# A change to a kernel

A Trainium2 kernel in raw Bass. Each change is traced through the code before it is run; then its result is given, and at the end why.

## The inputs

From the reference program:

~~~python
D_MODEL = 2048
BATCH = 1
SEQ = 512
DEPTH = 1
DEC_BATCH = 8
DEC_SEQ = 1
PAST_LEN = 512
PAGE_SIZE = 128
ATTN_HEADS = 8
ATTN_HEAD_DIM = 128
IDX_HEADS = 16
IDX_HEAD_DIM = 64
TOPK_MAX = 256
Q_BLOCK = 128
RET_HEADS = 8
RET_DK = 128
RET_DV = 128
RET_CHUNK = 128
ROPE_BASE = 10000.0
D_FF = 4 * D_MODEL
EPS = 1e-6
MIX_WIDTH = ATTN_HEADS * ATTN_HEAD_DIM + RET_HEADS * RET_DV
PROJ_SPLITS = (ATTN_HEADS * ATTN_HEAD_DIM, ATTN_HEAD_DIM, ATTN_HEAD_DIM,
               IDX_HEADS * IDX_HEAD_DIM, IDX_HEAD_DIM, IDX_HEADS,
               RET_HEADS * RET_DK, RET_HEADS * RET_DK, RET_HEADS * RET_DV, RET_HEADS * RET_DV)
PROJ_WIDTH = sum(PROJ_SPLITS)
kernel_name = 'dsa_retention_parallel_hybrid_step'
_drawn_inputs = setup_inputs
def setup_inputs(seed: int = 0) -> dict:
    key = jax.random.key(seed)
    ks = jax.random.split(key, 17)
    n_pages = PAST_LEN // PAGE_SIZE
    used = DEC_BATCH * n_pages
    n_pool = used + max(1, used // 4)
    f32 = jnp.float32
    gamma = 1.0 - jnp.exp2(-5.0 - jnp.arange(RET_HEADS, dtype=f32))
    ret_std = jnp.sqrt(1.0 / (1.0 - gamma ** 2)) * (RET_DK ** -0.5)
    page_table = jax.random.permutation(ks[6], n_pool)[:used].reshape(DEC_BATCH, n_pages).astype(jnp.int32)
    return {
        'x_prompt': jax.random.normal(ks[0], (BATCH, SEQ, D_MODEL), f32),
        'x_sample': jax.random.normal(ks[1], (DEC_BATCH, DEC_SEQ, D_MODEL), f32),
        'cache_k': jax.random.normal(ks[2], (n_pool, PAGE_SIZE, ATTN_HEAD_DIM), f32),
        'cache_v': jax.random.normal(ks[3], (n_pool, PAGE_SIZE, ATTN_HEAD_DIM), f32),
        'cache_idx_k': jax.random.normal(ks[4], (n_pool, PAGE_SIZE, IDX_HEAD_DIM), f32),
        'state_ret': jax.random.normal(ks[5], (DEC_BATCH, RET_HEADS, RET_DK, RET_DV), f32) * ret_std[None, :, None, None],
        'page_table': page_table,
        'norm1_g': 1.0 + 0.02 * jax.random.normal(ks[7], (D_MODEL,), f32),
        'w_in': jax.random.normal(ks[8], (D_MODEL, PROJ_WIDTH), f32) * (D_MODEL ** -0.5),
        'idx_k_norm_g': 1.0 + 0.02 * jax.random.normal(ks[9], (IDX_HEAD_DIM,), f32),
        'idx_k_norm_b': 0.02 * jax.random.normal(ks[10], (IDX_HEAD_DIM,), f32),
        'w_out': jax.random.normal(ks[11], (MIX_WIDTH, D_MODEL), f32) * (MIX_WIDTH ** -0.5),
        'norm2_g': 1.0 + 0.02 * jax.random.normal(ks[12], (D_MODEL,), f32),
        'w_up': jax.random.normal(ks[13], (D_MODEL, D_FF), f32) * (D_MODEL ** -0.5),
        'w_down': jax.random.normal(ks[14], (D_FF, D_MODEL), f32) * (D_FF ** -0.5),
        'final_norm_g': 1.0 + 0.02 * jax.random.normal(ks[15], (D_MODEL,), f32),
    }
def setup_inputs(seed=0):
    import zlib
    import numpy as np
    out = dict(_drawn_inputs(seed))
    spreads = {}
    factors = {'norm2_g': 3.364, 'final_norm_g': 2.733}
    for name, (base, spread) in spreads.items():
        noise = np.random.default_rng([zlib.crc32(name.encode()), seed]).standard_normal(out[name].shape)
        drawn = base * np.exp(spread * noise) if base else spread * noise
        out[name] = __import__('jax').numpy.asarray(drawn.astype(out[name].dtype))
    for name, factor in factors.items():
        out[name] = (out[name] * factor).astype(out[name].dtype)
    return out
~~~

## The kernel

This version passes the check below. Parts that the changes do not touch are left out, as marked.

~~~python
from contextlib import ExitStack, contextmanager
import concourse.bass as bass
from concourse import mybir
P = 128
D = 2048
KT = D // P
NP_, NS = 512, 8
T = NP_ + NS
HT = T // 2
QB = NP_ // P
NH = 8
IH, ID = 16, 64
TOPK = 128
PAGES = 4
CL = PAGES * P
CW = CL + 2
# ... lines 17 to 19 left out
EPS = 1e-6
MASKED = -1e30
TAKEN = -3.0e38
OFF_QA, OFF_KA, OFF_VA, OFF_QI = 0, 1024, 1152, 1280
OFF_KI, OFF_QR, OFF_KR, OFF_VR, OFF_GR = 2304, 2384, 3408, 4432, 5456
KIWI = ID + IH
RING = 4
TILE_QI, TILE_QA, TILE_VA, TILE_HEAD, TILE_OUT, TILE_MLP = 2, 10, 18, 19, 51, 67
TAKEN0 = 2
UNITS = 2 * TILE_MLP + NCHUNK * (2 * CH + KT)
LAST_TILE, LAST_UNIT = TILE_MLP + 24 * (NCHUNK - 1), UNITS - 2 * CH - KT
# ... lines 31 to 35 left out
X = mybir.AxisListType.X
def unit_of(tile):
    return 2 * tile
class Chain:
    def __init__(self, eng, sem):
        self.eng, self.sem, self.n, self.at = eng, sem, 0, 0
    def __call__(self, ins):
# ... lines 43 to 48 stand in the diff
        with self.eng.Fori(0, count) as i:
            self.at, self.n = at + i * per, n
            yield i
            assert self.n - n == per, f"{self.n - n} steps in a round, not {per}"
        self.at, self.n = at, n + count * per
def build(nc, x_prompt, x_sample, cache_k, cache_v, cache_idx_k, state_ret, page_table, norm1_g, w_in,
          idx_k_norm_g, idx_k_norm_b, w_out, norm2_g, w_up, w_down, final_norm_g, shapes_const, rotary, decay,
          y_p, y_s, k_p, v_p, ik_p, rs_p, k_s, v_s, ik_s, rs_s):
    ctx = ExitStack()
    with ctx:
        BASE = 16512
        def at(name, offset, shape, dt=F32):
            return nc.alloc_sbuf_tensor_at(name, shape, dt, offset=BASE + offset)
        def sem(name):
            return ctx.enter_context(nc.semaphore(name))
        a_hi = at("a_hi", 0, [P, KT, T], F32R)
# ... lines 65 to 72 left out
        x_in = at("x_in", M0, [P, QB, D])
        kpages = at("kpages", M0, [P, NS * PAGES, P])
        vpages = at("vpages", M0 + 16640, [P, NS * PAGES, P])
        R0 = 140800
        xr = at("xr", R0, [P, KT, T])
        qi = at("qi", R0, [P, 8, T])
        qa = at("qa", R0 + 16640, [P, NH, T])
        ipages = at("ipages", R0 + 16640, [P, NS * PAGES, ID])
# ... lines 81 to 99 left out
        for name, shape, dt, nbytes in (
                ("const", [P, 368], F32, 1472), ("ones", [P, P], F32, 512), ("gcol", [P, 48], F32, 192),
                ("rb", [P, T], F32, 2080), ("kt", [P, T], F32, 2080), ("vtok", [P, QB, P], F32, 2048),
                ("vs", [NS, P], F32, 512), ("kit", [P, T], F32, 2080), ("wi", [P, 5, IH], F32, 320),
                ("am", [P, QB - 1, NP_], BF16, 3072), ("st", [P, 96], F32, 384), ("pt_i", [1, 32], I32, 128)):
# ... lines 105 to 108 left out
        const, ones, gcol, rb, kt, vtok, vs, kit, wi, am, st, pt_i = small.values()
        assert o <= 188960
        kit_o = at("kit_o", 174080 + AM_OFFSET, [P, NP_])
        cs = at("cs", 188960, [P, 2, T])
        H0 = 193120
        xs_in = at("xs_in", H0, [NS, D])
        graw = at("graw", H0 + 8192, [48, P])
        lng = at("lng", H0 + 8704, [P, 2, ID])
        rdiag = at("rdiag", H0 + 11296, [P, 5, P])
# ... lines 118 to 120 left out
        kiwi = at("kiwi", H0 + 11296, [KIWI, T])
# ... lines 122 to 124 left out
        score = at("score", H0, [P, QB - 1, NP_])
        score_s = at("score_s", H0 + 6144, [NS, CW])
# ... lines 127 to 150 left out
        ident, cmask = const[:, 0:P], const[:, P:2 * P]
        zeta, gamma = const[:, 256:288].rearrange("p (k h) -> p k h", h=NH), const[:, 288:296]
        expand, fold = const[0:NS, 296:360], const[0:64, 360:368]
        g1, g2, gf = gcol[:, 0:16], gcol[:, 16:32], gcol[:, 32:48]
        G = ctx.enter_context(nc.psum_tensor("product", [P, 4, 512], F32))
        B = ctx.enter_context(nc.psum_tensor("banks", [P, 4, 512], F32))
        def pair(p, rows=P):
            return G[0:rows, 2 * p:2 * p + 2, 0:HT]
        def halves(x):
            return x.rearrange("p (a b) -> p a b", a=2)
        def one(i):
            return bass.ds(i, 1)
        def row(x, i):
            return x[:, one(i), :].rearrange("p o n -> p (o n)")
        QOFF = [0, 128, 384, 768]
        KOFF = [0, 512, 896, 1152]
        xt_dram = nc.dram_tensor("x_transposed", (P, KT * T), F32).ap()
        s_raw = [sem(f"weights_loaded_{u}") for u in range(2)]
# ... lines 169 to 179 stand in the diff
        (s_pi, s_pk, s_pv, s_qis, s_st, s_sk, s_ss, s_sr, s_sw, s_scs, s_ams, s_qam, s_at, s_ak, s_aq, s_ax,
         s_nms, s_exps, s_ps, s_dg, s_apt, s_so) = (
            sem(n) for n in (
                "ipages_loaded", "kpages_loaded", "vpages_loaded", "sample_iq", "ipages_turned", "sample_ik",
                "sample_dots", "sample_relu", "sample_weighed", "sample_scores", "sample_mask", "sample_q",
                "kpages_turned", "sample_k", "sample_qk", "mask_spread", "sample_max", "sample_exp", "sample_p",
                "own_diag", "sample_p_turned", "sample_o"))
        (s_qc, s_swap, s_rq, s_rk, s_xp, s_xd, s_nm, s_exp, s_pn, s_dh, s_rs, s_rst, s_rso, s_rv, s_vbd, s_sq,
         s_th, s_hs, s_head) = (
            sem(n) for n in (
# ... lines 190 to 193 left out
        (s_t1h, s_t1p, s_t1, s_xb, s_n2, s_n2m, s_n2v, s_n2s, s_rb2, s_t2h, s_t2, s_b, s_nf, s_nfm, s_nfv, s_nfs, s_yt,
         s_yx, s_ye, s_out, s_rn, s_chain) = (
            sem(n) for n in (
# ... lines 197 to 199 left out
        s_fin = [sem("rows_scaled_vector"), sem("rows_scaled_scalar")]
        block = ctx.enter_context(nc.Block())
        @block.sync
        def _(sp):
            def load_unit(slot, n, src, cols=P):
                if not isinstance(n, int) or n >= 2:
                    sp.wait_ge(s_lo, n - 1)
# ... lines 207 to 235 stand in the diff
            load_unit(0, unit_of(TILE_VA), rows(w_in, 0, OFF_VA))
            load_unit(1, unit_of(TILE_VA) + 1, rows(w_in, 1, OFF_VA))
            with sp.Fori(0, NH) as i:
                for u in range(8):
                    off = (OFF_VR, OFF_QR, OFF_KR, OFF_GR)[u // 2]
                    load_unit(u % 2, unit_of(TILE_HEAD) + 8 * i + u, rows(w_in, u % 2, off + P * i))
                    if u == 4:
                        sp.wait_ge(s_head, i + 1)
                        sp.dma_start(dh[:, :], decay[one(i), :, :].rearrange("a p n -> (a p) n")).then_inc(s_dh, 16)
                        sp.wait_ge(s_rso, 16 * i + 16)
                        sp.dma_start(rs[:, :, :], state_ret[:, one(i), :, :].rearrange("b a d e -> d (b a) e")
                                     ).then_inc(s_rs, 16)
            with sp.Fori(0, KT // 2) as i:
# ... lines 249 to 259 left out
            sp.wait_ge(s_kvo, 64)
            sp.wait_ge(s_rst, 16 * NH + 16)
            sp.wait_ge(s_rso, 16 * NH + 16)
            for n, (s, count, tb, half) in enumerate(PIECES):
                sp.wait_ge(s_fin[s], count)
                cols = slice(half * D // 2, (half + 1) * D // 2)
                sp.dma_start(y_p[0, tb * P:(tb + 1) * P, cols], out_t[:, tb, cols]).then_inc(s_out, 16)
            sp.wait_ge(s_fin[1], ACT_PIECES + 1)
            sp.dma_start(y_s.rearrange("b o d -> (b o) d"), out_s[:, :]).then_inc(s_out, 16)
            sp.wait_ge(s_out, 16 * (2 * QB + 1))
        @block.gpsimd
        def _(pool):
# ... lines 272 to 278 left out
            def low_units(first, last):
                with pool.Fori(0, (last - first) // RING) as i:
                    for u in range(RING):
                        slot, raw = (first + u) % RING, u % 2
                        pool.wait_ge(s_hi, first + 4 * i + u + 1)
                        pool.wait_ge(s_raw[raw], 16 * (2 * i + (first + u) // 2 + 1))
# ... lines 285 to 293 left out
        def _(pe):
            def unit(n, slot, hi, lo, out, first, last, k0=0, cols=P, ready=None, ready_at=0):
                pe.wait_ge(s_lo, n + 1)
                for k in range(8):
                    if ready is not None:
                        if ready is s_t1:
                            pe.wait_ge(*((s_t1p, k0 + k + 1) if k0 + k < NH else (s_t1, k0 + k + 1 - NH)))
                        else:
                            pe.wait_ge(ready, ready_at + k0 + k + 1)
# ... lines 303 to 308 left out
            def tile(m, m_static, n, base_unit, cols=P, ready=None, between=None):
                out = pair(m_static % 2)[0:cols]
                if m_static >= 2:
                    pe.wait_ge(s_evac, m - 1)
                a = unit(n, base_unit % RING, a_hi, a_lo, out, True, False, 0, cols, ready)
                a.then_inc(s_used, 1)
                if between:
                    between()
                b = unit(n + 1, (base_unit + 1) % RING, a_hi, a_lo, out, False, True, 8, cols, ready)
                b.then_inc(s_used, 1)
            def turn(out, x, n):
                return nc.tensor.transpose(out, x, ident[0:n, 0:n])
# ... lines 321 to 345 stand in the diff
                    last = turn(B[:, b, tb * rows_:(tb + 1) * rows_], src[:, tb * P:(tb + 1) * P], rows_)
                last.then_inc(s_y, 1)
                turn(B[0:NS, b + 1, 0:rows_], src[:, NP_:T], rows_).then_inc(s_y, 1)
            def turn_kiwi():
                pe.wait_ge(s_rbd, 1)
                turn_tokens(1, kiwi, KIWI, 1, 0)
            def turn_index_keys():
                pe.wait_ge(s_ln, 1)
                pe.wait_ge(s_yd, 4)
                for tb in range(QB):
                    last = turn(B[:, 0, tb * P:(tb + 1) * P], ki_dup[:, tb, :], P)
                last.then_inc(s_kit, 1)
                turn(B[:, 1, 0:NS], ki_dup[0:NS, 4, :], NS)
# ... lines 359 to 367 stand in the diff
                         unit_of(TILE_QI + 2 + u))
            qi_tile(6)
# ... lines 370 to 377 stand in the diff
                        pe.wait_ge(s_evac, TILE_QA)
                    mm(B[:, j % 4, 0:P * (b + 1)], qi[:, h // 2, b * P:(b + 1) * P],
                       (kit, kit_o)[h % 2][:, 0:P * (b + 1)]).then_inc(s_is, 1)
                    j += 1
            pe.wait_ge(s_pi, 16 * NS * PAGES)
            pe.wait_ge(s_qis, 1)
            for step in range(NS + 2):
                if step < NS:
                    if step >= 2:
                        pe.wait_ge(s_sk, step - 1)
                    for g in range(0, PAGES, 2):
                        last = turn(G[:, step % 2, g // 2 * P:(g // 2 + 1) * P],
                                    ipages[:, PAGES * step + g:PAGES * step + g + 2, :].rearrange("p a d -> p (a d)"), P)
# ... lines 391 to 406 left out
            pe.wait_ge(s_pk, 16 * NS * PAGES)
# ... lines 408 to 429 left out
            def turn_sample_probs():
# ... lines 431 to 435 left out
                mm(B[0:NS, 1, 0:64], fold, diag_s[:, :]).then_inc(s_apt, 1)
            tile(TILE_VA, TILE_VA, unit_of(TILE_VA), unit_of(TILE_VA), between=turn_sample_probs)
            pe.wait_ge(s_xd, TAKEN0)
            pe.wait_ge(s_pv, 16 * NS * PAGES)
# ... lines 440 to 445 left out
            mm(B[:, 1, 0:64], vs[:, :], pown_s[:, :]).then_inc(s_so, 1)
            with pe.Fori(0, NH) as i:
# ... lines 448 to 454 left out
                def values_and_scores():
# ... lines 456 to 461 left out
                    turn(B[0:NS, fill(1), 0:P], rv[:, NP_:T], P).then_inc(s_xp, 1)
# ... lines 463 to 466 left out
                def output_and_decay():
# ... lines 468 to 481 left out
                    turn(B[0:NS, fill(16), 0:P], rk[:, NP_:T], P).then_inc(s_xp, 1)
# ... lines 483 to 494 left out
                for j in range(2):
                    x = fill(17 + j)
                    pe.wait_ge(s_xd, e0 + TAKEN0 + 17)
                    mm(B[:, x, :], ks_tok[:, :], vbd[:, 4 * j:4 * j + 4, :]).then_inc(s_xp, 1)
# ... lines 499 to 512 left out
                for n, cols in enumerate((slice(0, NP_), slice(NP_, T))):
                    pe.wait_ge(s_sq, 2 * i + 1 + n)
                    mm(B[:, fill(22 + n), 0:cols.stop - cols.start], ones[:, :], rv[:, cols]).then_inc(s_xp, 1)
# ... lines 516 to 519 left out
            pe.wait_ge(s_n2, KT + 1)
# ... lines 521 to 527 left out
            def down(m0, n0, ready_at, t, u):
                pe.wait_ge(s_evac, m0 + CH + t - 1)
                unit(n0 + 16 + t, (unit_of(TILE_MLP) + u) % RING, b_hi, b_lo, pair((TILE_MLP + u) % 2), True, True,
                     ready=s_b, ready_at=ready_at).then_inc(s_used, 1)
            def turn_rows(f):
# ... lines 533 to 538 left out
                turn(B[0:NS, b + 1, 0:P], yt[:, f % 2, NP_:T], P).then_inc(s_yx, 1)
# ... lines 540 to 557 left out
            turn_rows(KT - 1)
        @block.scalar
        def _(act):
            def high(n, slot, raw, cols=P, first=False):
                act.wait_ge(s_raw[raw], 16 * (n // 2 + 1) if isinstance(n, int) else n)
                if not first:
                    act.wait_ge(s_used, n - 3)
                nc.scalar.copy(w_hi[:, slot, :, 0:cols], w_raw[:, raw, :, 0:cols]).then_inc(s_hi, 1)
            def high_at(base, four_i, u):
                act.wait_ge(s_raw[u % 2], 8 * four_i + 16 * ((base + u) // 2 + 1))
                act.wait_ge(s_used, four_i + base + u - 3)
# ... lines 569 to 604 stand in the diff
            act.dma_start(k_p[0].rearrange("(k p) d -> p k d", p=P), kout[:, :, :]).then_inc(s_kvo, 16)
            act.dma_start(k_s.rearrange("b o d -> (b o) d"), kout_s[:, :]).then_inc(s_kvo, 16)
            act.wait_ge(s_lnv, 1)
            act_fn(st[:, 10:15], st[:, 5:10], ACT.Sqrt).then_inc(s_lns, 1)
            act.wait_ge(s_ln, 1)
            act.dma_start(ik_p[0].rearrange("(k p) d -> p k d", p=P), ki_dup[:, 0:QB, 0:ID]).then_inc(s_rst, 16)
            act.dma_start(ik_s.rearrange("b o d -> (b o) d"), ki_dup[0:NS, 4, 0:ID]).then_inc(s_rso, 16)
            with act.Fori(0, 4) as i:
# ... lines 613 to 620 stand in the diff
                    act_fn(relu_p[:, j % 2, 0:P * (b + 1)], B[:, j % 4, 0:P * (b + 1)], ACT.Relu).then_inc(s_rl, 1)
                    j += 1
            act.wait_ge(s_ss, NS)
            act_fn(relu_s[:, :, :], G[:, 2:4, 0:257], ACT.Relu).then_inc(s_sr, 1)
# ... lines 625 to 633 stand in the diff
                nc.scalar.copy(kt_b[:, b % 2, 0:CL], B[:, b % 2, :])
                nc.scalar.copy(kt_b[:, b % 2, CL:CL + 1], kt[:, NP_ + b:NP_ + b + 1]).then_inc(s_ak, 1)
            act.wait_ge(s_nms, 1)
            act_fn(p_s[:, :], p_s[:, :], ACT.Exp, bias=st[0:64, 42:43], accum_out=st[0:64, 43:44]).then_inc(s_exps, 1)
            for u in range(2):
                high(unit_of(TILE_HEAD) + 2 + u, (unit_of(TILE_HEAD) + 2 + u) % RING, u)
# ... lines 640 to 642 left out
            with act.Fori(0, NH) as i:
                base, i8 = unit_of(TILE_HEAD) + 4, 8 * i
# ... lines 645 to 652 left out
                for b in range(QB):
                    act.wait_ge(s_nm, 4 * i + b + 1)
                    n = slice(QOFF[b], QOFF[b] + P * (b + 1))
                    act_fn(p_h[:, n], p_h[:, n], ACT.Exp, bias=st[:, 25 + b:26 + b],
                           accum_out=st[:, 29 + b:30 + b]).then_inc(s_exp, 1)
# ... lines 658 to 668 left out
                act.wait_ge(s_evac, TILE_HEAD + 4 * i + 4)
                act_fn(t2[:, :], rg[:, :], ACT.Tanh, scale=0.5).then_inc(s_th, 1)
                act.wait_ge(s_xd, 24 * i + TAKEN0 + 20)
                act_fn(rv[:, 0:NP_], ro[:, 0:NP_], ACT.Square).then_inc(s_sq, 1)
                act.wait_ge(s_xd, 24 * i + TAKEN0 + 22)
                act_fn(rv[:, NP_:T], ro[:, NP_:T], ACT.Square).then_inc(s_sq, 1)
                act.dma_start(rs_p[0, one(i), :, :].rearrange("a d e -> (a d) e"), rst[:, :]).then_inc(s_rst, 16)
                act.dma_start(rs_s[:, one(i), :, :].rearrange("b a d e -> d (b a) e"), rs[:, :, :]).then_inc(s_rso, 16)
                act.wait_ge(s_xd, 24 * i + TAKEN0 + 24)
                act_fn(rk[:, :], rv[:, :], ACT.Sqrt).then_inc(s_hs, 1)
            act.wait_ge(s_used, unit_of(TILE_OUT))
            for k in range(KT):
                if k == KT - 1:
                    act.wait_ge(s_head, NH + 1)
                nc.scalar.copy(a_hi[:, k, :], mix[:, k, :]).then_inc(s_t1h, 1)
            act.dma_start(xr[:, :, :].rearrange("p k t -> p (k t)"), xt_dram).then_inc(s_xb, 16)
# ... lines 685 to 688 left out
            for k in range(KT):
                act_fn(a_hi[:, k, :], xr[:, k, :], ACT.Identity, scale=g2[:, k:k + 1]).then_inc(s_t2h, 1)
            act.wait_ge(s_n2v, 1)
            act_fn(ny[:, :], nv[:, :], ACT.Sqrt).then_inc(s_n2s, 1)
            first, last_down = unit_of(TILE_MLP) + 4, UNITS - KT
# ... lines 694 to 696 left out
            def rows_of(f):
# ... lines 698 to 700 left out
                nc.scalar.copy(out_s[:, f * P:(f + 1) * P], B[0:NS, b + 1, 0:P]).then_inc(s_ye, 1)
# ... lines 702 to 705 left out
            for f in range(KT - 5, KT):
                if f == KT - 1:
                    act.wait_ge(s_nfv, 1)
                    act_fn(st[:, 75:80], st[:, 70:75], ACT.Sqrt).then_inc(s_nfs, 1)
                rows_of(f)
            act.wait_ge(s_rn, 1)
            act.wait_ge(s_ye, KT)
            for s, _, tb, half in PIECES:
                if s == 1:
                    x = out_t[:, tb, half * D // 2:(half + 1) * D // 2]
                    act_fn(x, x, ACT.Identity, scale=st[:, 75 + tb:76 + tb]).then_inc(s_fin[1], 1)
            act_fn(out_s[:, :], out_s[:, :], ACT.Identity, scale=st[0:NS, 79:80]).then_inc(s_fin[1], 1)
        @block.vector
        def _(dve):
            v = nc.vector
            step = Chain(dve, s_chain)
            def newton(y, var, t):
                step(v.reciprocal(y, y))
                step(v.tensor_tensor(t, var, y, ALU.mult))
                step(v.tensor_tensor(t, t, y, ALU.mult))
                step(v.tensor_scalar(t, t, -0.5, 1.5, ALU.mult, ALU.add))
# ... lines 727 to 742 stand in the diff
            for tb in range(5):
                last = v.tensor_scalar(rdiag[:, tb, :], ident, st[:, 10 + tb:11 + tb], None, ALU.mult)
            last.then_inc(s_diag, 1)
            dve.wait_ge(s_rbm, 1)
# ... lines 747 to 764 stand in the diff
            dve.wait_ge(s_y, 4)
            v.tensor_copy(ki5[0:NS, 4, :], B[0:NS, 1, 0:KIWI]).then_inc(s_yd, 1)
            dve.wait_ge(s_yd, 4)
            dve.wait_ge(s_lng, 32)
            ki, mu, var, y5, t5 = ki5[:, :, 0:ID], st[:, 20:25], st[:, 5:10], st[:, 10:15], st[:, 15:20]
            def spread(x):
                return x.unsqueeze(2).to_broadcast([P, 5, ID])
            def per_column(x):
                return x.unsqueeze(1).to_broadcast([P, 5, ID])
            wscale = IH ** -0.5 * ID ** -0.5
            step(v.tensor_scalar(wi[:, :, :], ki5[:, :, ID:KIWI], wscale, None, ALU.mult))
            step(v.tensor_tensor(zw[:, :, :], wi[0:NS, 4, :].unsqueeze(1).to_broadcast([NS, NS, IH]),
                                 ident[0:NS, 0:NS].unsqueeze(2).to_broadcast([NS, NS, IH]), ALU.mult))
# ... lines 778 to 788 left out
            step(v.tensor_tensor(xc[:, :, :], xc[:, :, :], per_column(lng[:, 0, :]), ALU.mult))
            dve.wait_ge(s_spill, 16)
            v.tensor_tensor(ki_dup[:, :, 0:ID], xc[:, :, :], per_column(lng[:, 1, :]), ALU.add)
            v.tensor_tensor(ki_dup[:, :, ID:2 * ID], xc[:, :, :], per_column(lng[:, 1, :]), ALU.add).then_inc(s_ln, 1)
            dve.wait_ge(s_ln, 1)
            v.memset(kit[ID:P, :], 0.0)
            v.memset(kit_o[0:ID, :], 0.0)
# ... lines 796 to 805 stand in the diff
                    scaled(halves(row(qi, t)), TILE_QI + t, (TILE_QI + u) % 2)
            qi_taken(6)
            dve.wait_ge(s_kit, 2)
            v.tensor_copy(kit[0:ID, 0:NP_], B[0:ID, 0, :])
            v.tensor_copy(kit_o[ID:P, :], B[ID:P, 0, :]).then_inc(s_kitd, 1)
            v.tensor_copy(wis[:, :], B[:, 1, NS:2 * NS])
            v.tensor_copy(kit[0:ID, NP_:T], B[0:ID, 1, 0:NS]).then_inc(s_kitd, 1)
            qi_taken(7)
            dve.wait_ge(s_evac, TILE_QA)
            q4 = qis[:, :].rearrange("p (b x) -> p b x", x=144)[:, :, 0:IH].rearrange("p b (t two) -> p t b two", two=2)
            for rows_ in (slice(0, ID), slice(ID, P)):
                v.tensor_copy(q4[rows_, :, :, 0], qi[0:ID, :, NP_:T])
                last = v.tensor_copy(q4[rows_, :, :, 1], qi[ID:P, :, NP_:T])
# ... lines 819 to 841 stand in the diff
                    dve.wait_ge(s_ss, b - 1)
# ... lines 843 to 848 stand in the diff
            v.tensor_copy(score_s[:, CL:CL + 1], B[0:NS, 0, 256:257])
            for half in range(2):
                last = v.tensor_copy(score_s[:, 0:CL].rearrange("b (j two n) -> b two j n", two=2, n=P)[:, half],
                                     B[0:NS, half, 0:256].rearrange("b (j n) -> b j n", n=P))
            last.then_inc(s_scs, 1)
            dve.wait_ge(s_scs, 1)
# ... lines 855 to 873 stand in the diff
            v.tensor_copy(qam[:, :].rearrange("p (b x) -> p b x", x=72)[:, :, 0:NH],
                          qa[:, :, NP_:T].rearrange("p h b -> p b h")).then_inc(s_qam, 1)
            v.tensor_scalar(score_s[:, :], score_s[:, :], TAKEN, MASKED, ALU.not_equal, ALU.mult).then_inc(s_ams, 1)
            for b in range(1, QB):
                n = P * (b + 1)
                last = v.tensor_scalar(am[:, b - 1, 0:n], score[:, b - 1, 0:n], TAKEN, MASKED, ALU.not_equal, ALU.mult)
            step(last)
            scale = P ** -0.5
            dve.wait_ge(s_ax, 1)
            step(v.tensor_copy(halves(am_s[:, :]), G[0:64, 2:4, 0:257]))
            dve.wait_ge(s_aq, NS)
            step(v.scalar_tensor_tensor(out=halves(p_s[:, :]), in0=B[0:64, 2:4, 0:257], scalar=scale,
                                        in1=halves(am_s[:, :]), op0=ALU.mult, op1=ALU.add))
            v.tensor_reduce(st[0:64, 42:43], p_s[:, :], X, ALU.max, negate=True).then_inc(s_nms, 1)
            dve.wait_ge(s_exps, 1)
            step(v.reciprocal(st[0:64, 44:45], st[0:64, 43:44]))
            v.tensor_scalar(p_s[:, :], p_s[:, :], st[0:64, 44:45], None, ALU.mult).then_inc(s_ps, 1)
# ... lines 891 to 904 left out
            v.tensor_tensor(mix[:, 0:NH, NP_:T], o_own, mix[:, 0:NH, NP_:T], ALU.add).then_inc(s_head, 1)
            with step.loop(NH, 12) as i:
# ... lines 907 to 910 left out
                def rotate(out, m, p, s_out, nth, c):
                    dve.wait_ge(s_used, 2 * m + 2)
                    dve.wait_ge(s_swap, 2 * i + nth)
# ... lines 914 to 918 left out
                    v.tensor_tensor(out, out, t2[:, :], ALU.add).then_inc(s_out, 1)
# ... lines 920 to 925 left out
                for b in range(QB):
                    n = slice(QOFF[b], QOFF[b] + P * (b + 1))
                    x = full(2 + b)
                    v.scalar_tensor_tensor(out=p_h[:, n], in0=B[:, x, 0:P * (b + 1)], scalar=scale,
                                           in1=cmask if b == 0 else am[:, b - 1, 0:P * (b + 1)],
                                           op0=ALU.mult, op1=ALU.add).then_inc(s_xd, 1)
                    dve.wait_ge(s_xd, e0 + TAKEN0 + b + 3)
                    v.tensor_reduce(st[:, 25 + b:26 + b], p_h[:, n], X, ALU.max, negate=True).then_inc(s_nm, 1)
# ... lines 934 to 951 left out
                v.tensor_tensor(ktok[:, :, :], B[:, full(15), :].rearrange("p (k d) -> p k d", d=P),
                                st[:, 37:41].unsqueeze(2).to_broadcast([P, QB, P]), ALU.mult).then_inc(s_xd, 1)
                v.tensor_copy(ks_tok[:, :], B[0:NS, full(16), 0:P]).then_inc(s_xd, 1)
                v.tensor_tensor(vbd[:, :, :], vs_tok[:, :].unsqueeze(1).to_broadcast([NS, NS, P]),
                                ident[0:NS, 0:NS].unsqueeze(2).to_broadcast([NS, NS, P]), ALU.mult).then_inc(s_vbd, 1)
                scaled(halves(rg[:, :]), m0 + 3, (TILE_HEAD + 1) % 2)
                dve.wait_ge(s_rs, 16 * i + 16)
                for j in range(2):
                    r4 = rs[:, 4 * j:4 * j + 4, :]
                    v.scalar_tensor_tensor(out=r4, in0=r4, scalar=st[:, 41:42],
                                           in1=B[:, full(17 + j), :].rearrange("p (b e) -> p b e", e=P),
                                           op0=ALU.mult, op1=ALU.add).then_inc(s_xd, 1)
# ... lines 964 to 966 left out
                for n, cols in enumerate((slice(0, NP_), slice(NP_, T))):
                    v.tensor_scalar(rv[:, cols], B[:, full(22 + n), 0:cols.stop - cols.start], 1.0 / P, EPS,
                                    ALU.mult, ALU.add).then_inc(s_xd, 1)
# ... lines 970 to 983 left out
            with step.loop(KT // 2, 2) as i:
                for u in range(2):
# ... lines 986 to 989 left out
                    v.tensor_tensor(halves(xt), pair((TILE_OUT + u) % 2), halves(xt), ALU.add).then_inc(s_evac, 1)
# ... lines 991 to 993 left out
                    v.tensor_tensor(ssum[:, :], ssum[:, :], sq[:, :], ALU.add).then_inc(s_n2, 1)
            def inverse_rms(s_m, s_v, s_s, between=None):
                dve.wait_ge(s_m, 1)
                v.tensor_scalar(halves(nv[:, :]), B[:, 0:2, 0:HT], 1.0 / D, EPS, ALU.mult, ALU.add).then_inc(s_v, 1)
# ... lines 998 to 1009 left out
            def hidden(m0, n0):
                with step.loop(CH // 2, 4) as i:
                    for u in range(2):
                        t = 2 * i + u
                        dve.wait_ge(s_used, n0 + 4 * i + 2 * u + 2)
                        v.scalar_tensor_tensor(out=halves(u1[:, :]), in0=pair((TILE_MLP + u) % 2), scalar=0.0,
                                               in1=halves(rb[:, :]), op0=ALU.max, op1=ALU.mult).then_inc(s_evac, 1)
# ... lines 1017 to 1021 left out
            def add_down(n0, t, u, xt):
                dve.wait_ge(s_used, n0 + 16 + t + 1)
                v.tensor_tensor(halves(xt), pair((TILE_MLP + u) % 2), halves(xt), ALU.add).then_inc(s_evac, 1)
# ... lines 1025 to 1050 left out
            v.tensor_scalar(st[0:NS, 74:75], G[0:NS, 2, 4:5], 1.0 / D, EPS, ALU.mult, ALU.add).then_inc(s_nfv, 1)
            dve.wait_ge(s_nfs, 1)
            newton(st[:, 75:80], st[:, 70:75], st[:, 80:85])
            v.tensor_copy(st[:, 85:86], st[:, 75:76]).then_inc(s_rn, 1)
            dve.wait_ge(s_ye, KT)
            for s, _, tb, half in PIECES:
                if s == 0:
                    x = out_t[:, tb, half * D // 2:(half + 1) * D // 2]
                    v.tensor_scalar(x, x, st[:, 75 + tb:76 + tb], None, ALU.mult).then_inc(s_fin[0], 1)
# ... lines 1060 to 1063 left out
def shape_constants():
# ... lines 1065 to 1067 left out
    const = np.zeros((P, 368), np.float32)
# ... lines 1069 to 1081 left out
    rotary = np.stack([np.concatenate([cos, cos]), np.concatenate([-sin, sin])], axis=1).astype(np.float32)
# ... lines 1083 to 1095 left out
        args.append(nc.dram_tensor(name, a.shape, _mybir.dt.from_np(a.dtype), kind="ExternalInput").ap())
    for i, shape in enumerate(_OUTS):
# ... lines 1098 to 1101 left out
~~~

## The check

Each version is built for the chip and then run in the instruction-level simulator with its race detector on. The run must end, and the outputs must be finite and agree with the reference within bounds. A version can fail by a data race, a semaphore race, a deadlock, NaN or inf, wrong values, a read of memory that it has not written, or a refusal by the build. The simulator fills memory that was never written with NaN and refuses most reads of bytes that still belong to an earlier tile.

## Change 1, to the kernel above

~~~diff
--- before.py
+++ after.py
@@ -43,6 +43,12 @@
         ins.then_inc(self.sem, 1)
         self.n += 1
         self.eng.wait_ge(self.sem, self.at + self.n)
+    def mark(self, ins):
+        ins.then_inc(self.sem, 1)
+        self.n += 1
+        return self.n
+    def wait(self, n):
+        self.eng.wait_ge(self.sem, self.at + n)
     @contextmanager
     def loop(self, count, per):
         at, n = self.at, self.n
@@ -169,11 +175,11 @@
         s_hi, s_lo, s_used = sem("weights_hi"), sem("weights_lo"), sem("weights_used")
         s_evac = sem("tile_taken")
         s_x = [sem(f"x_loaded_{u}") for u in range(5)]
-        (s_cst, s_rot, s_gr, s_lng, s_pt, s_set, s_ssq, s_gt, s_gc, s_xt, s_xr, s_a0, s_spill, s_var, s_sqrt,
+        (s_cst, s_rot, s_gr, s_lng, s_pt, s_set, s_ssq, s_gt, s_gc, s_xt, s_xr, s_a0h, s_a0, s_spill, s_var, s_sqrt,
          s_diag, s_rbm, s_rbd, s_y, s_yd, s_kvo, s_lnv, s_lns, s_ln, s_kit, s_kitd, s_is, s_rl, s_ic) = (
             sem(n) for n in (
                 "consts_loaded", "rotary_loaded", "gains_loaded", "ln_loaded", "pages_listed", "set_up",
-                "squares_summed", "gains_turned", "gains_ready", "x_turned", "xr_ready", "a0_ready", "x_spilled",
+                "squares_summed", "gains_turned", "gains_ready", "x_turned", "xr_ready", "a0_hi", "a0_ready", "x_spilled",
                 "var_ready", "sqrt_ready", "diag_ready", "rms_spread", "rms_ready", "kv_turned", "kv_taken",
                 "kv_stored", "ln_var", "ln_sqrt", "ln_done", "kit_turned", "kit_ready",
                 "index_dots", "index_relu", "index_added"))
@@ -207,29 +213,36 @@
                 sp.dma_start(w_raw[:, slot, :, 0:cols], src.rearrange("(k p) c -> p k c", p=P)).then_inc(s_raw[slot], 16)
             def rows(w, half, col, cols=P):
                 return w[half * 1024:half * 1024 + 1024, bass.ds(col, cols)]
+            sp.dma_start(const[:, :], shapes_const).then_inc(s_cst, 16)
+            sp.dma_start(xs_in[:, :], x_sample.rearrange("b o d -> (b o) d")).then_inc(s_x[4], 16)
+            for tb in range(QB):
+                if tb == QB - 1:
+                    load_unit(0, 0, rows(w_in, 0, OFF_KA))
+                sp.dma_start(x_in[:, tb, :], x_prompt[0, tb * P:(tb + 1) * P, :]).then_inc(s_x[tb], 16)
+            load_unit(1, 1, rows(w_in, 1, OFF_KA))
             sp.dma_start(pt_i[:, :], page_table.rearrange("b j -> (b j)")[None, :]).then_inc(s_pt, 16)
-            for tb in range(QB):
-                sp.dma_start(x_in[:, tb, :], x_prompt[0, tb * P:(tb + 1) * P, :]).then_inc(s_x[tb], 16)
-            sp.dma_start(xs_in[:, :], x_sample.rearrange("b o d -> (b o) d")).then_inc(s_x[4], 16)
-            load_unit(0, 0, rows(w_in, 0, OFF_KA))
-            load_unit(1, 1, rows(w_in, 1, OFF_KA))
-            sp.wait_ge(s_xr, KT)
-            sp.dma_start(xt_dram, xr[:, :, :].rearrange("p k t -> p (k t)")).then_inc(s_spill, 16)
             load_unit(0, 2, rows(w_in, 0, OFF_KI, KIWI), KIWI)
             load_unit(1, 3, rows(w_in, 1, OFF_KI, KIWI), KIWI)
             sp.wait_ge(s_pt, 16)
+            def qi_unit(i, u):
+                load_unit(u % 2, unit_of(TILE_QI) + 4 * i + u, rows(w_in, u % 2, OFF_QI + 256 * i + P * (u // 2)))
+            def load_pages(j):
+                page = sp.value_load(pt_i[0:1, one(j)])
+                for dst, cache, s in ((ipages, cache_idx_k, s_pi), (kpages, cache_k, s_pk), (vpages, cache_v, s_pv)):
+                    sp.dma_start(dst[:, one(j), :], cache[one(page), :, :].rearrange("a p d -> p a d")).then_inc(s, 16)
+            qi_unit(0, 0)
+            qi_unit(0, 1)
             sp.wait_ge(s_spill, 16)
             sp.wait_ge(s_a0, KT)
-            with sp.Fori(0, 4) as i:
+            qi_unit(0, 2)
+            qi_unit(0, 3)
+            with sp.Fori(1, 4) as i:
                 for u in range(4):
-                    load_unit(u % 2, unit_of(TILE_QI) + 4 * i + u, rows(w_in, u % 2, OFF_QI + 256 * i + P * (u // 2)))
-                    for v in range(2):
-                        j = 8 * i + 2 * u + v
-                        page = sp.value_load(pt_i[0:1, one(j)])
-                        for dst, cache, s in ((ipages, cache_idx_k, s_pi), (kpages, cache_k, s_pk),
-                                              (vpages, cache_v, s_pv)):
-                            sp.dma_start(dst[:, one(j), :], cache[one(page), :, :].rearrange("a p d -> p a d")
-                                         ).then_inc(s, 16)
+                    qi_unit(i, u)
+                    for v in range(3 if u < 2 else 2):
+                        load_pages(10 * i + (0, 3, 6, 8)[u] + v - 10)
+            for j in range(30, 32):
+                load_pages(j)
             with sp.Fori(0, 4) as i:
                 for u in range(4):
                     load_unit(u % 2, unit_of(TILE_QA) + 4 * i + u, rows(w_in, u % 2, OFF_QA + 256 * i + P * (u // 2)))
@@ -321,25 +334,26 @@
             def mm(out, lhsT, rhs, start=True, stop=True):
                 return nc.tensor.matmul(out, lhsT, rhs, start=start, stop=stop, skip_group_check=True)
             pe.wait_ge(s_cst, 16)
+            pe.wait_ge(s_x[4], 16)
+            for f in range(KT):
+                last = turn(G[:, 0, f * NS:(f + 1) * NS], xs_in[:, f * P:(f + 1) * P], NS)
+            last.then_inc(s_xt, 1)
             pe.wait_ge(s_gr, 48)
-            turn(B[:, 3, 0:48], graw[:, :], 48).then_inc(s_gt, 1)
-            for tb in range(5):
+            turn(G[:, 1, 0:48], graw[:, :], 48).then_inc(s_gt, 1)
+            for tb in range(QB):
                 pe.wait_ge(s_x[tb], 16)
-            for f in range(KT):
-                b = 2 * (f % 2)
-                if f == 1:
-                    pe.wait_ge(s_gc, 1)
-                if f >= 2:
-                    pe.wait_ge(s_xr, f - 1)
+                for q in range(4):
+                    if tb:
+                        pe.wait_ge(s_xr, 4 * tb + q - 2)
+                    for r in range(4):
+                        last = turn(B[:, q, r * P:(r + 1) * P], x_in[:, tb, (4 * q + r) * P:(4 * q + r + 1) * P], P)
+                    last.then_inc(s_xt, 1)
+            tile(0, 0, 0, 0, ready=s_a0)
+            def spread_rms():
+                pe.wait_ge(s_diag, 1)
                 for tb in range(QB):
-                    turn(B[:, b, tb * P:(tb + 1) * P], x_in[:, tb, f * P:(f + 1) * P], P)
-                turn(B[:, b + 1, 0:NS], xs_in[:, f * P:(f + 1) * P], NS).then_inc(s_xt, 1)
-            tile(0, 0, 0, 0, ready=s_a0)
-            pe.wait_ge(s_xr, KT)
-            pe.wait_ge(s_diag, 1)
-            for tb in range(QB):
-                mm(B[:, 0, tb * P:(tb + 1) * P], ones[:, :], rdiag[:, tb, :])
-            mm(B[:, 1, 0:NS], ones[0:NS, :], rdiag[0:NS, 4, 0:NS]).then_inc(s_rbm, 1)
+                    mm(B[:, 0, tb * P:(tb + 1) * P], ones[:, :], rdiag[:, tb, :])
+                mm(B[:, 1, 0:NS], ones[0:NS, :], rdiag[0:NS, 4, 0:NS]).then_inc(s_rbm, 1)
             def turn_tokens(nth, src, rows_, m, b):
                 pe.wait_ge(s_evac, m + 1)
                 for tb in range(QB):
@@ -359,9 +373,9 @@
                 turn(B[:, 1, NS:2 * NS], zw[:, :, :].rearrange("b c h -> b (c h)"), NS).then_inc(s_kit, 1)
             def qi_tile(t, **kw):
                 tile(TILE_QI + t, TILE_QI + t, unit_of(TILE_QI + t), unit_of(TILE_QI + t), **kw)
-            tile(1, 1, 2, 2, KIWI, between=lambda: turn_tokens(0, kt, P, 0, 2))
-            qi_tile(0, between=turn_kiwi)
-            qi_tile(1)
+            tile(1, 1, 2, 2, KIWI, between=spread_rms)
+            qi_tile(0, between=lambda: turn_tokens(0, kt, P, 0, 2))
+            qi_tile(1, between=turn_kiwi)
             with pe.Fori(0, 2) as i:
                 for u in range(2):
                     tile(TILE_QI + 2 + 2 * i + u, TILE_QI + 2 + u, unit_of(TILE_QI + 2) + 4 * i + 2 * u,
@@ -370,8 +384,8 @@
             qi_tile(7, between=turn_index_keys)
             pe.wait_ge(s_kitd, 2)
             j = 0
-            for b in range(1, QB):
-                for h in range(IH):
+            for h in range(IH):
+                for b in range(1, QB):
                     if j >= 4:
                         pe.wait_ge(s_rl, j - 3)
                     if b == 1 and h == IH - 2:
@@ -569,36 +583,34 @@
                 nc.scalar.copy(w_hi[:, (base + u) % RING, :, :], w_raw[:, u % 2, :, :]).then_inc(s_hi, 1)
             def act_fn(out, in_, fn, **kw):
                 return nc.scalar.activation(out, in_, fn, **kw)
-            act.dma_start(const[:, :], shapes_const).then_inc(s_cst, 16)
             for n, g in enumerate((norm1_g, norm2_g, final_norm_g)):
                 act.dma_start(graw[16 * n:16 * n + 16, :], g.rearrange("(k p) -> k p", p=P)).then_inc(s_gr, 16)
-            act.dma_start(cs[:, :, :], rotary).then_inc(s_rot, 16)
-            for n, g in enumerate((idx_k_norm_g, idx_k_norm_b)):
-                act.dma_start(lng[:, n, :], g[None, :].to_broadcast([P, ID])).then_inc(s_lng, 16)
             act.wait_ge(s_set, 1)
-            for tb in range(5):
+            for nth, tb in enumerate((4, 0, 1, 2, 3)):
                 act.wait_ge(s_x[tb], 16)
-                if tb:
-                    act.wait_ge(s_ssq, tb)
-                if tb < QB:
-                    sqs = act_fn(G[:, :, :].rearrange("p a b -> p (a b)"), x_in[:, tb, :], ACT.Square,
-                                 accum_out=st[:, tb:tb + 1])
-                else:
-                    sqs = act_fn(G[0:NS, :, :].rearrange("p a b -> p (a b)"), xs_in[:, :], ACT.Square,
-                                 accum_out=st[0:NS, 4:5])
-                sqs.then_inc(s_ssq, 1)
+                n = NS if tb == 4 else P
+                for half in range(2):
+                    if nth or half:
+                        act.wait_ge(s_ssq, 2 * nth + half)
+                    x = (xs_in[:, :] if tb == 4 else x_in[:, tb, :])[:, half * 1024:(half + 1) * 1024]
+                    act_fn(G[0:n, 2:4, :].rearrange("p a b -> p (a b)"), x, ACT.Square,
+                           accum_out=st[0:n, 5 * half + tb:5 * half + tb + 1]).then_inc(s_ssq, 1)
+                if tb == 2:
+                    high(0, 0, 0, first=True)
+            act.wait_ge(s_gc, 1)
             for f in range(KT):
-                if f == 8:
-                    high(0, 0, 0, first=True)
+                if f == 4:
                     high(1, 1, 1, first=True)
-                b = 2 * (f % 2)
-                act.wait_ge(s_xt, f + 1)
-                nc.scalar.copy(xr[:, f, 0:NP_], B[:, b, :])
-                nc.scalar.copy(xr[:, f, NP_:T], B[:, b + 1, 0:NS]).then_inc(s_xr, 1)
+                act.wait_ge(s_xr, 4 * (QB - 1) + f // 4 + 2)
+                act_fn(a_hi[:, f, :], xr[:, f, :], ACT.Identity, scale=g1[:, f:f + 1]).then_inc(s_a0h, 1)
+            act.dma_start(xt_dram, xr[:, :, :].rearrange("p k t -> p (k t)")).then_inc(s_spill, 16)
             high(2, 2, 0, KIWI, first=True)
             high(3, 3, 1, KIWI, first=True)
             act.wait_ge(s_var, 1)
             act_fn(st[:, 10:15], st[:, 5:10], ACT.Sqrt).then_inc(s_sqrt, 1)
+            act.dma_start(cs[:, :, :], rotary).then_inc(s_rot, 16)
+            for n, g in enumerate((idx_k_norm_g, idx_k_norm_b)):
+                act.dma_start(lng[:, n, :], g[None, :].to_broadcast([P, ID])).then_inc(s_lng, 16)
             high(4, 0, 0)
             high(5, 1, 1)
             act.wait_ge(s_yd, 2)
@@ -613,8 +625,8 @@
                 for u in range(4):
                     high_at(unit_of(TILE_QI) + 2, 4 * i, u)
             j = 0
-            for b in range(1, QB):
-                for h in range(IH):
+            for h in range(IH):
+                for b in range(1, QB):
                     act.wait_ge(s_is, j + 1)
                     if j >= 2:
                         act.wait_ge(s_ic, j - 1)
@@ -625,9 +637,10 @@
             with act.Fori(0, 4) as i:
                 for u in range(4):
                     high_at(unit_of(TILE_QA) + 2, 4 * i, u)
-            for u in range(2):
-                high(unit_of(TILE_HEAD) + u, (unit_of(TILE_HEAD) + u) % RING, u)
             for b in range(NS):
+                if b in (2, 4):
+                    u = b // 2 - 1
+                    high(unit_of(TILE_HEAD) + u, (unit_of(TILE_HEAD) + u) % RING, u)
                 act.wait_ge(s_at, b + 1)
                 if b >= 2:
                     act.wait_ge(s_aq, b - 1)
@@ -727,16 +740,23 @@
                 step(v.tensor_tensor(y, y, t, ALU.mult))
             step(v.memset(ones[:, :], 1.0))
             v.memset(st[:, :], 1.0).then_inc(s_set, 1)
+            dve.wait_ge(s_xt, 1)
+            v.tensor_copy(xr[:, :, NP_:T], G[:, 0, 0:KT * NS].rearrange("p (f n) -> p f n", n=NS)).then_inc(s_xr, 1)
             dve.wait_ge(s_gt, 1)
-            v.tensor_copy(gcol[:, :], B[:, 3, 0:48]).then_inc(s_gc, 1)
+            v.tensor_copy(gcol[:, :], G[:, 1, 0:48]).then_inc(s_gc, 1)
+            for tb in range(QB):
+                for q in range(4):
+                    dve.wait_ge(s_xt, 4 * tb + q + 2)
+                    v.tensor_copy(xr[:, 4 * q:4 * q + 4, tb * P:(tb + 1) * P],
+                                  B[:, q, :].rearrange("p (f n) -> p f n", n=P)).then_inc(s_xr, 1)
             dve.wait_ge(s_gc, 1)
             for f in range(KT):
-                dve.wait_ge(s_xr, f + 1)
-                step(v.tensor_scalar(a_hi[:, f, :], xr[:, f, :], g1[:, f:f + 1], None, ALU.mult))
+                dve.wait_ge(s_a0h, f + 1)
                 v.scalar_tensor_tensor(out=a_lo[:, f, :], in0=xr[:, f, :], scalar=g1[:, f:f + 1],
                                        in1=a_hi[:, f, :].bitcast(F32), op0=ALU.mult, op1=ALU.subtract).then_inc(s_a0, 1)
-            dve.wait_ge(s_ssq, 5)
-            v.tensor_scalar(st[:, 5:10], st[:, 0:5], 1.0 / D, EPS, ALU.mult, ALU.add).then_inc(s_var, 1)
+            dve.wait_ge(s_ssq, 10)
+            step(v.tensor_tensor(st[:, 5:10], st[:, 0:5], st[:, 5:10], ALU.add))
+            v.tensor_scalar(st[:, 5:10], st[:, 5:10], 1.0 / D, EPS, ALU.mult, ALU.add).then_inc(s_var, 1)
             dve.wait_ge(s_sqrt, 1)
             newton(st[:, 10:15], st[:, 5:10], st[:, 15:20])
             dve.wait_ge(s_cst, 16)
@@ -747,18 +767,19 @@
             v.tensor_copy(rb[:, 0:NP_], B[:, 0, :])
             v.tensor_copy(rb[:, NP_:T], B[:, 1, 0:NS]).then_inc(s_rbd, 1)
             dve.wait_ge(s_rbd, 1)
-            dve.wait_ge(s_rot, 16)
-            for n in range(2):
-                step(v.tensor_tensor(cs[:, n, :], cs[:, n, :], rb[:, :], ALU.mult))
             def scaled(out, m, p, rows_=P):
                 dve.wait_ge(s_used, 2 * m + 2)
                 v.tensor_tensor(out, pair(p, rows_), halves(rb[0:rows_, :]), ALU.mult).then_inc(s_evac, 1)
             scaled(halves(kt[:, :]), 0, 0)
+            scaled(halves(kiwi[:, :]), 1, 1, KIWI)
             dve.wait_ge(s_y, 1)
             v.tensor_copy(kout[:, :, :], B[:, 2, :].rearrange("p (k d) -> p k d", d=P)).then_inc(s_yd, 1)
             dve.wait_ge(s_y, 2)
             v.tensor_copy(kout_s[:, :], B[0:NS, 3, 0:P]).then_inc(s_yd, 1)
-            scaled(halves(kiwi[:, :]), 1, 1, KIWI)
+            def qi_taken(t):
+                scaled(halves(qi[:, t, :]), TILE_QI + t, (TILE_QI + t) % 2)
+            dve.wait_ge(s_spill, 16)
+            qi_taken(0)
             step(v.memset(ki5[:, 4, :], 0.0))
             dve.wait_ge(s_y, 3)
             v.tensor_copy(ki5[:, 0:QB, :], B[:, 0, 0:QB * KIWI].rearrange("p (k d) -> p k d", d=KIWI)).then_inc(s_yd, 1)
@@ -796,10 +817,10 @@
             v.memset(qam[:, :], 0.0)
             v.memset(kis[:, :, :, :], 0.0)
             step(v.memset(qis[:, :], 0.0))
-            def qi_taken(t):
-                scaled(halves(qi[:, t, :]), TILE_QI + t, (TILE_QI + t) % 2)
-            qi_taken(0)
             qi_taken(1)
+            dve.wait_ge(s_rot, 16)
+            for n in range(2):
+                step(v.tensor_tensor(cs[:, n, :], cs[:, n, :], rb[:, :], ALU.mult))
             with dve.Fori(0, 2) as i:
                 for u in range(2):
                     t = 2 + 2 * i + u
@@ -819,23 +840,20 @@
             last.then_inc(s_qis, 1)
             dve.wait_ge(s_kvo, 32)
             j = 0
-            for b in range(1, QB):
-                n = P * (b + 1)
-                for h in range(IH):
+            for h in range(IH):
+                for b in range(1, QB):
+                    n = P * (b + 1)
                     dve.wait_ge(s_rl, j + 1)
                     if h == 0:
                         ins = v.tensor_scalar(score[:, b - 1, 0:n], relu_p[:, j % 2, 0:n], wi[:, b, h:h + 1], None,
                                               ALU.mult)
                     else:
-                        dve.wait_ge(s_ic, j)
+                        dve.wait_ge(s_ic, j - 2)
                         ins = v.scalar_tensor_tensor(out=score[:, b - 1, 0:n], in0=relu_p[:, j % 2, 0:n],
                                                      scalar=wi[:, b, h:h + 1], in1=score[:, b - 1, 0:n],
                                                      op0=ALU.mult, op1=ALU.add)
                     ins.then_inc(s_ic, 1)
                     j += 1
-                dve.wait_ge(s_ic, j)
-                diag = score[:, b - 1, b * P:(b + 1) * P]
-                step(v.tensor_tensor(diag, diag, cmask, ALU.add))
             for b in range(NS):
                 dve.wait_ge(s_st, b + 1)
                 if b >= 2:
@@ -843,6 +861,11 @@
                 v.tensor_copy(kis[0:ID, b % 2, 0, 0:256], G[0:ID, b % 2, 0:256])
                 v.tensor_copy(kis[ID:P, b % 2, 1, 0:256], G[ID:P, b % 2, 0:256])
                 v.tensor_copy(kis[0:ID, b % 2, 0, 256:257], kit[0:ID, NP_ + b:NP_ + b + 1]).then_inc(s_sk, 1)
+            dve.wait_ge(s_ic, j)
+            for b in range(1, QB):
+                diag = score[:, b - 1, b * P:(b + 1) * P]
+                last = v.tensor_tensor(diag, diag, cmask, ALU.add)
+            step(last)
             dve.wait_ge(s_sw, 1)
             v.memset(kt_b[:, :, CL + 1:CW], 0.0)
             v.memset(score_s[:, CL + 1:CW], MASKED)
@@ -855,19 +878,25 @@
             dve.wait_ge(s_rst, 16)
             dve.wait_ge(s_rso, 16)
             with step.loop(4, 4 * 4 * 2) as i:
-                def take(scores, n_rows):
-                    for _ in range(TOPK // 8 // 4):
-                        m8 = st[0:n_rows, 48:56]
-                        step(v.max(m8, scores))
-                        v.tensor_copy(st[:, 65:66], st[:, 64:65])
-                        step(v.match_replace(scores, m8, scores, TAKEN))
-                        v.tensor_copy(st[:, 65:66], st[:, 64:65])
+                def take(*blocks):
+                    at0 = None
+                    for r in range(TOPK // 8 // 4 * 2):
+                        for n, scores in enumerate(blocks):
+                            m8 = st[0:scores.shape[0], (48, 56)[n]:(48, 56)[n] + 8]
+                            if r:
+                                step.wait(at0 + n)
+                                v.tensor_copy(st[:, 65:66], st[:, 64:65])
+                            at = step.mark(v.match_replace(scores, m8, scores, TAKEN) if r % 2 else v.max(m8, scores))
+                            if n == 0:
+                                first = at
+                        at0 = first
+                    step.wait(at)
+                    v.tensor_copy(st[:, 65:66], st[:, 64:65])
                 for u in range(2):
-                    take(score[:, 2 * u, 0:256 * (u + 1)], P)
                     if u == 0:
-                        take(score[:, 1, 0:3 * P], P)
+                        take(score[:, 0, 0:2 * P], score[:, 1, 0:3 * P])
                     else:
-                        take(score_s[:, :], NS)
+                        take(score[:, 2, :], score_s[:, :])
                     t = 2 * i + u
                     scaled(halves(row(qa, t)), TILE_QA + t, (TILE_QA + u) % 2)
             dve.wait_ge(s_evac, TILE_VA)
~~~

### Trace

1. Hunks in order.
 - Chain gains `mark` and `wait`: an increment without a wait, and the wait alone (s_chain).
 - New semaphore s_a0h.
 - SP: const, xs_in and x_in are loaded first, units 0 and 1 among them. Units 4 and 5 are loaded before the s_spill and s_a0 waits. Page loads are regrouped over pt_i, ipages, kpages and vpages.
 - PE: sample rows are turned into G bank 0 and gains into G bank 1. x_in is turned per token block into B banks 0-3 (s_xt, s_xr). spread_rms moves inside tile(1), the kt turning inside qi_tile(0), and turn_kiwi inside qi_tile(1).
 - Index dots: the h loop becomes the outer one on PE, ACT and DVE (s_is, s_rl, s_ic).
 - ACT: squares go by halves into G banks 2-3 and st 0:10. a_hi is written by ACT, the spill is issued from ACT, cs and lng are loaded later, and the high calls for the head are moved.
 - DVE: xr is filled by block, kiwi is taken earlier, qi_taken(0) and qi_taken(1) move, cs is scaled later, the diagonal mask is added later, and top-k is interleaved over two blocks.

2. Turning of x. s_xt is 1 after the sample rows and 4*tb+q+2 after bank q of block tb. DVE waits exactly `4 * tb + q + 2`. s_xr is 1 after the sample copy and 4*tb+q+2 after that block's copy. Does PE overwrite a bank too early? At tb=1, q=0 it waits s_xr >= 2, which is the copy of (0,0). At tb=2, q=1 it waits 7, the copy of (1,1), numbered 4+1+2 = 7. At tb=3, q=3 it waits 13, the copy of (2,3), numbered 13. `pe.wait_ge(s_xr, 4 * tb + q - 2)` closes it.

3. a_hi on ACT. At f=0 it waits 12+0+2 = 14, the (3,0) copy. At f=7 it waits 15 and at f=15 it waits 17, the last copy. gcol is covered by `act.wait_ge(s_gc, 1)`. DVE's a_lo waits s_a0h f+1, so both a_hi and xr are complete. An Identity with a [P,1] scale into a_hi is also the form of the later g2 line. The spill DMA follows the wait for 17, so every byte of xr is written by then.

4. G banks. The squares use `G[0:n, 2:4, :]`, 1024 columns, while PE and DVE use banks 0 and 1, so no bank is shared. tile(0) writes banks 0 and 1 only after s_a0 >= 1, which follows DVE's reads of both. tile(1) writes banks 2 and 3 after s_lo >= 3. That follows high(2) on ACT, issued after the last square, and the Trainium skill states that ScalarE's queue is strict FIFO. The accumulators use columns tb and 5+tb. s_ssq reaches 10, and `dve.wait_ge(s_ssq, 10)` matches. st was set to 1.0, so unused sample rows hold finite values.

5. Reuse of xr by qi. qi[:, 0] lies at R0, the start of xr. DVE's own reads precede it, with `step` waits between, and the DMA read is covered by `dve.wait_ge(s_spill, 16)`. Page indices for i=1 are 0-2, 3-5, 6-7 and 8-9; i=3 ends at 29; the last loop takes 30 and 31. All 32 are covered once.

6. spread_rms inside tile(1). PE issues unit 2, then waits s_diag. DVE reaches s_diag after s_a0, s_ssq and s_sqrt, none of which needs tile(1). ACT makes units 2 and 3 before `act.wait_ge(s_var, 1)`, so tile(1) can finish. rb is written and s_rbd is 1. DVE then takes kt (s_used 2, s_evac 1) and kiwi (s_used 4, s_evac 2). kiwi shares H0+11296 with rdiag, whose PE reads precede unit 3; s_used 4 closes that.

7. qi_tile(0) is m=2 with units 4 and 5. It waits s_evac >= 1 and s_lo >= 5. SP loads unit 4 at s_lo >= 3 and unit 5 at s_lo >= 4. ACT issues `high(4, 0, 0)` (s_used >= 1) and `high(5, 1, 1)` (s_used >= 2). Between the two units PE turns kt into B banks 2 and 3, and s_y becomes 1 and then 2. DVE copies kout and kout_s, so s_yd is 2. Unit 5 follows and s_used reaches 6.

8. qi_tile(1) is m=3 with units 6 and 7, since unit_of(3) is 6. Its first unit runs before `between`, as `tile` has `a = unit(n, ...)` and only then `between()`. `unit` opens with `pe.wait_ge(s_lo, n + 1)`, here s_lo >= 7. Who makes unit 6? SP loads it at s_lo >= 5, after the spill and s_a0, which is reachable. Pool's low part waits `s_hi, first + 4 * i + u + 1`, so s_hi >= 7 is needed for unit 6.

9. ACT after high(5) runs, with no left-out line between: `act.wait_ge(s_yd, 2)`, the k_p and k_s DMAs, `act.wait_ge(s_lnv, 1)`, the Sqrt with s_lns, `act.wait_ge(s_ln, 1)`, the ik_p and ik_s DMAs, then the Fori whose body is `high_at(unit_of(TILE_QI) + 2, 4 * i, u)`. With TILE_QI = 2 that base is 6. Hence s_hi stands at 6 until both s_lnv and s_ln have arrived.

10. Can s_lnv arrive without unit 6? DVE after s_yd 2 waits s_spill, runs qi_taken(0) (s_used >= 6, met by unit 5, s_evac 3), sets ki5 row 4, then waits `dve.wait_ge(s_y, 3)`. It also waits s_y 4, s_yd 4 and s_lng before the normalisation. The s_lnv increment itself is in an unprinted stretch, but s_ln is printed after all these waits, and ACT needs s_ln as well. So DVE must see s_y >= 3.

11. Who raises s_y to 3? Only turn_tokens increments it, twice a call: kt gives 1 and 2, kiwi gives 3 and 4. The kiwi call is turn_kiwi, now `qi_tile(1, between=turn_kiwi)`, issued after the unit 6 matmuls. Before the change it stood in `qi_tile(0, between=turn_kiwi)`, after unit 4, which ACT makes ahead of the s_lnv wait.

12. Values at the stop: PE waits s_lo >= 7 with 6; Pool waits s_hi >= 7 with 6; ACT waits on the normalisation (s_lnv, or at latest s_ln) with 0; DVE waits s_y >= 3 with 2. The cycle is PE -> Pool -> ACT -> DVE -> PE. Could a loop written elsewhere supply s_hi? Later high calls stand behind the same in-order ACT stream, so none can run first.

13. Remaining places. In the index dots, step j belongs to block b = j % 3 + 1, and its predecessor on the same score block is j-3, whose s_ic count is j-2; `dve.wait_ge(s_ic, j - 2)` closes it. relu_p slots alternate by j and ACT waits s_ic j-1. The deferred cmask add follows `dve.wait_ge(s_ic, j)` with j = 48. In take, 8 rounds of 2 blocks give 16 marks a call and 32 a loop round, equal to `4 * 4 * 2`. In round r, block n waits at0+n, the previous round's mark of that block; the m8 columns 48:56 and 56:64 are disjoint. None of this is reached.

14. Weighing. Everything up to tile qi(0) is ordered, with no race found there. The circular wait depends only on program order and semaphore counts, so it holds on every schedule and is met before the reordered index and top-k code. The forecast is a hang at unit 6, with turn_kiwi placed behind weights that ACT makes only after the key normalisation.

Verdict before the run: it deadlocks (chance of passing: 2 in 100).

### Result

The version deadlocked.

~~~text
DeadlockException: Deadlock detected!
simulate(): machine quiescent with 43 timeline(s) still parked — deadlock:
  core 0 I-1415: parked on SemWait { wait: SyncWait { sync_type: semaphore, id: 103, ant_name: Some("weights_lo"), wait_mode: sem_ge_imm, wait_value: Some(7), wait_reg: None }, receive_overhead_ns: 29 }
  core 0 I-1432: parked on Devic
~~~

## Trying a fix

Steps 8 to 12 found this fault: instruction I-1415 waits for weights_lo (s_lo) 7, which is unit 6 at the opening of qi_tile(1). The key transposes must precede that unit, so turn_kiwi goes back between units 4 and 5, behind the kt transposes.

~~~diff
--- before.py
+++ after.py
@@ -375,6 +375,6 @@
                 tile(TILE_QI + t, TILE_QI + t, unit_of(TILE_QI + t), unit_of(TILE_QI + t), **kw)
             tile(1, 1, 2, 2, KIWI, between=spread_rms)
-            qi_tile(0, between=lambda: turn_tokens(0, kt, P, 0, 2))
-            qi_tile(1, between=turn_kiwi)
+            qi_tile(0, between=lambda: (turn_tokens(0, kt, P, 0, 2), turn_kiwi()))
+            qi_tile(1)
             with pe.Fori(0, 2) as i:
                 for u in range(2):
~~~

After unit 4 the kiwi transposes need s_rbd 1 and s_evac 2; DVE supplies both from units 0 to 3. Then s_y reaches 4 and unit 5 follows, whose weights ACT makes before its s_yd wait, so normalisation can release unit 6. Banks 0 and 1 were read into rb before s_rbd; kt keeps banks 2 and 3. The main risk is a second fault in the reordered later code or in buffers whose addresses are left out. Chance of passing: 85 in 100.

The patched version failed with a data race.

~~~text
RaceCondition: Single-core race (core 0)
WRITE(st_91) without proper synchronization with prior op WRITE(st_91) which is DVE instruction #181, but this WRITE is only synchronized with DVE instructions through #180.
Prior Instruction I-6347 : DVE TensorCopy wait:S[vector_step]>=R[DVE_tmp_6344] out=[dt.float32@st_91_set+65:[[96, 128], [1, 1]]] in=[dt.float32@st_91_set+64:[[96, 128], [1, 1]]] 
Current Instruction I-6352 : DVE TensorCopy wait:S[vector_step]>=R[DVE_tmp_6349] out=[dt.float32@st_91_set+65:[[96, 128], [1, 1]]] in=[dt.float32@st_91_set+64:[[96, 128], [1, 1]]] 
~~~

### A second try, on top of the first

The deadlock is gone; the race was hidden behind it. Both instructions are DVE copies of st column 64 into column 65, and the prior one is #181 while the sync reaches #180. In take, block 1's copy stands after block 0's mark and before block 1's. The next round's copy for block 0 waits for at0, the mark of block 0, which is ahead of that copy, so two writes of column 65 are unordered. The interleaving with one shared column set this off. A repair has to order each copy behind the previous one into its column. With column 65 + n, block n waits for its own previous mark, which follows its own previous copy. A stronger wait would undo the interleaving. The copy after `step.wait(at)` is already ordered, since the last mark follows every copy.

~~~diff
--- before.py
+++ after.py
@@ -886,5 +886,5 @@
                             if r:
                                 step.wait(at0 + n)
-                                v.tensor_copy(st[:, 65:66], st[:, 64:65])
+                                v.tensor_copy(st[:, 65 + n:66 + n], st[:, 64:65])
                             at = step.mark(v.match_replace(scores, m8, scores, TAKEN) if r % 2 else v.max(m8, scores))
                             if n == 0:
~~~

Columns 65 and 66 now each have one writer chain inside take. Across calls, block 0's round 1 waits for a mark that follows the closing copy into column 65. No count changes, and st has 96 columns; no printed line uses column 66. What remains is a left-out use of that column, or a further fault in the sample attention or the heads, which the run may not have reached. Chance of passing: 86 in 100.

The patched version passed the check.

The pass confirms both repairs together. The run of the first patch had already gone past the deadlock and into `take`, and the patched version was not run on a chip. It cures both faults, but gives up the move of `turn_kiwi` behind unit 6. Try 1 says the transposes "must precede that unit": too strong, since it is enough that no wait ahead of unit 6's high part needs them. That column 66 is free rests partly on left-out lines; no race showed there. Try 2 names only the pair of block 1's copy and block 0's copy of the next round. The two copies of one round are unordered as well: block 1's copy waits for block 1's previous mark, which stands ahead of block 0's copy. The message fits the two copies of one round, which come first, and separate columns remove both pairs. No printed line reads column 65, and none writes column 64 after the memset to 1.0, so as far as the printed code shows the racing copies write the same unused value. The column change removes the race that the check reports and is not shown to change any output.

## Why change 1 failed

The deciding rule comes from the code: each in-order stream waits for an increment placed behind another's wait. Before the change `turn_kiwi` followed unit 4, which `high(4, 0, 0)` makes ahead of the normalisation waits. A chip would hang too, since the waits are real instructions.

The second fault has its own rule: a wait for a mark orders what stands ahead of that mark, and nothing behind it. Before the change `take` waited for each `max` and `match_replace` in turn, so every copy into the shared column stood ahead of an instruction whose increment was awaited before the next copy. Two interleaved chains that share the column lose that where each copy waits only for its own chain's previous mark.

The trace in hindsight. The forecast was right. Steps 8 to 11 decided it, and the message confirms step 8's value. Recounted: unit_of(3) = 6, s_hi = 6, s_y = 2, s_used = 6 and s_evac = 3 at the stop. One detail of step 1 is false: `qi_taken(1)` is an unchanged line of the diff, and only `qi_taken(0)` moves, while the scaling of `cs` now comes after `qi_taken(1)`. The forecast does not rest on it. Step 10 met the unprinted `s_lnv` increment and rested on the printed `s_ln` instead, which suffices. Steps 2 to 7 concern code before the stop, except for the page loads in step 5: they stand behind SP's load of unit 8, which also waits for `s_lo` at 7 and is never issued.

Step 13 covers code that the first run did not reach. Its counts for `take` hold, and the m8 columns are disjoint, but it did not look at the copy into `st[:, 65:66]`, which both blocks shared. The run of the first try reached that copy and showed the race; the patched version passed.

To carry over. When work is moved into a later tile's `between` slot, check that the weights of every unit issued ahead of it are made ahead of every wait, on the engine making them, that depends on that work. When two chains are interleaved, check also every scratch location that both write.
